# A change to a kernel

A Trainium2 kernel in raw Bass. Each change is traced through the code before it is run; then its result is given, and at the end why.

## The inputs

From the reference program:

~~~python
D_MODEL = 1024
BATCH = 1
SEQ = 1024
DEPTH = 1
GLA_HEADS = 4
GLA_DV = D_MODEL // GLA_HEADS
GLA_DK = GLA_DV // 2
GLA_RANK = 16
GLA_TAU = 16.0
GLA_CHUNK = 64
SWA_HD = 64
SWA_HEADS = D_MODEL // SWA_HD
SWA_KV_HEADS = 2
SWA_WINDOW = 128
ROPE_DIM = SWA_HD // 4
ROPE_THETA = 500000.0
D_FF = 2816
CONV_W = 3
N_BRANCH = 2
LN_EPS = 1e-5
RMS_EPS = 1e-6
ALPHA = (2.0 * DEPTH) ** 0.25
BETA = (8.0 * DEPTH) ** -0.25
N_MOD = 6
SPLITS = (
    GLA_HEADS * GLA_DK,
    GLA_HEADS * GLA_DK,
    GLA_HEADS * GLA_DV,
    GLA_HEADS * GLA_DV,
    GLA_RANK,
    SWA_HEADS * SWA_HD,
    SWA_KV_HEADS * SWA_HD,
    SWA_KV_HEADS * SWA_HD,
    N_BRANCH * D_MODEL,
)
D_IN = sum(SPLITS)
SPLIT_POINTS = tuple(int(v) for v in np.cumsum(SPLITS)[:-1])
_first_inputs = first_inputs
_narrow_inputs = first_inputs
DEPTH_2 = 2
GRID_W = 64
CTX_LEN = 256
N_EVEN = (DEPTH_2 + 1) // 2
N_ODD = DEPTH_2 // 2
NORM_EPS = 1e-6
ROPE_BASE = 10000.0
RET_HEADS = 8
RET_HD = 64
RWKV_HEADS = 8
def setup_inputs(seed=0):
    out = dict(first_inputs(seed))
    for name, value in second_inputs(seed + 1).items():
        if name != "x":
            out[name + "_2"] = value
    return out
def setup_inputs(seed=0):
    import zlib
    import numpy as np
    out = dict(_drawn_inputs(seed))
    spreads = {}
    factors = {}
    for name, (base, spread) in spreads.items():
        noise = np.random.default_rng([zlib.crc32(name.encode()), seed]).standard_normal(out[name].shape)
        drawn = base * np.exp(spread * noise) if base else spread * noise
        out[name] = __import__('jax').numpy.asarray(drawn.astype(out[name].dtype))
    for name, factor in factors.items():
        out[name] = (out[name] * factor).astype(out[name].dtype)
    return out
~~~

## The kernel

This version passes the check below. Parts that the changes do not touch are left out, as marked.

~~~python
import math
from collections import namedtuple
from contextlib import ExitStack, contextmanager
import numpy as np
import concourse.bass as bass
from concourse import mybir
F32 = mybir.dt.float32
I32 = mybir.dt.int32
U32 = mybir.dt.uint32
F32R = mybir.dt.float32r
ALU = mybir.AluOpType
ACT = mybir.ActivationFunctionType
AX_X = mybir.AxisListType.X
P = 128
D = 1024
KC = D // P
SEQ = 1024
NT = SEQ // P
CTX = 256
NTC = CTX // P
ALL = CTX + SEQ
NTA = ALL // P
# ... lines 23 to 25 left out
DMA = 16
@contextmanager
def stage(nc, name, *signals):
    sems = {s: nc.alloc_semaphore(f"{name}_{s}") for s in signals}
    with ExitStack() as mem:
        def sb(label, shape, dt=F32):
            return mem.enter_context(nc.sbuf_tensor(f"{name}_{label}", shape, dt))
        def ps(label, shape=(P, 512), dt=F32):
            return mem.enter_context(nc.psum_tensor(f"{name}_{label}", list(shape), dt))
        with nc.Block() as block:
            yield block, namedtuple("Signals", signals)(**sems), sb, ps
    nc.clear_and_free_semaphores(list(sems.values()))
    nc.all_engine_barrier()
def rows(start, n=P):
    return bass.ds(start, n)
def col_view(vec):
    return vec.rearrange("(k p) -> p k", p=P)
def ada_stage(nc, jobs):
    W = 512
    for n, (cs, w, b, out) in enumerate(jobs):
        M, N = len(cs), w.shape[1]
# ... lines 47 to 50 left out
            bias = sb("bias", [M, N])
# ... lines 52 to 107 left out
def gemm_stage(nc, name, hi, lo, kc, ntiles, w, out, width=512):
    N = w.shape[1]
# ... lines 110 to 117 left out
    half = ntiles // 2
# ... lines 119 to 127 left out
        def strips(eng, body, behind=None):
# ... lines 129 to 150 left out
            def load(st, par, col, wd):
                if not isinstance(st, int) or st >= 2:
                    if split:
                        sp.wait_ge(s.lo_done, st - 1)
                    else:
                        sp.wait_ge(s.mm, (st - 1) * ntiles)
                sp.dma_start(w_buf[:, par, :, :wd], w_v[:, :, bass.ds(col, wd)]).then_inc((s.w_even, s.w_odd)[par], DMA)
# ... lines 158 to 177 left out
            def body(st, par, col, wd):
                if not isinstance(st, int) or st >= 2:
                    eng.wait_ge(s.out_even if par == 0 else s.out_odd, (st - par) * (DMA // 2))
                for t in range(which, ntiles, 2):
                    bank = (par * ntiles + t) % nb
                    eng.wait_ge(s.mm, st * ntiles + t + 1)
                    if which == 0:
                        op = eng.activation(o_buf[:, par, t, :wd], acc[bank][:, :wd], ACT.Copy)
                    else:
                        op = eng.tensor_copy(o_buf[:, par, t, :wd], acc[bank][:, :wd])
                    op.then_inc(free, 1)
# ... lines 189 to 232 left out
    stored = (s.g_out0, s.g_out1, s.g_out2, s.g_out3)
    w_v = w.rearrange("(k p) n -> p k n", p=P)
    chunks, units = len(strips) * KC, len(plan)
    first = [min(u for u in range(units) if plan[u].strip == st) for st in range(len(strips))] + [units]
# ... lines 237 to 239 left out
    def load(eng, c):
        if c < chunks:
            col, wd = strips[c // KC]
            if c >= RAW:
                eng.wait_ge(s.g_lo, c - RAW + 1)
            eng.dma_start(raw[:, c % RAW, :wd], w_v[:, c % KC, col:col + wd]).then_inc(raw_in[c % RAW], DMA)
# ... lines 246 to 261 left out
        wd, bank, tt = strips[st][1], acc[u % 2], slice(tok, tok + P)
# ... lines 263 to 291 left out
    def all_landed(eng, upto=units):
# ... lines 293 to 296 left out
def norm_stage(nc, name, ident, src, row0, ntiles, hT, tok0, norm=None, scale=None, shift=None, weight=None,
               res=None, gate=None, alpha=1.0, affine=None, keep=None, final=None, res_row0=0):
    eps2 = 1e-5 if norm == "ln" else 1e-6
    with stage(nc, name, "rows_in", "x_even", "x_odd", "r_even", "r_odd", "gated", "x_free", "chain", "xn", "turned", "ps_free", "var", "std", "kept_even", "kept_odd", "cols") as (block, s, sb, ps):
# ... lines 301 to 303 left out
        g_row = sb("g_row", [P, D]) if affine else None
# ... lines 305 to 317 left out
        def _(act):
# ... lines 319 to 330 left out
            with act.Fori(0, ntiles // 2) as i:
                for par in range(2):
# ... lines 333 to 335 left out
                    if norm and final is None:
                        act.wait_ge(s.turned, 2 * i + par + 1)
                        for k in range(KC):
                            bank = 2 * par + k // 4
                            op = act.activation(hT[:, k, bass.ds(i * (2 * P) + (tok0 + par * P), P)],
                                                acc[bank][:, (k % 4) * P:(k % 4 + 1) * P], ACT.Identity,
                                                scale=cols[:, 0, k:k + 1], bias=cols[:, 1, k:k + 1])
# ... lines 343 to 379 left out
        def _(pe):
            if norm and final is None:
                pe.sem_inc(s.ps_free, 2)
                with pe.Fori(0, ntiles // 2) as i:
                    for par in range(2):
                        pe.wait_ge(s.xn, 2 * i + par + 1)
                        pe.wait_ge(s.ps_free, 2 * i + par + 1)
                        for k in range(KC):
                            bank = 2 * par + k // 4
# ... lines 389 to 450 left out
C_Q, C_K, C_V, C_R, C_LR, C_QB, C_GA, C_GB = 0, 512, 1024, 2048, 3072, 3088, 4368, 5392
GH, GDK, GDV, CH = 4, 128, 256, 64
# ... lines 453 to 455 left out
def project_stage(nc, name, ident, parts, w, tiles, kinds, hi=None, lo=None, gates=None, alpha=1.0, affine=None, norm="rms", final=None):
# ... lines 457 to 462 left out
    with stage(nc, name, "const", "cols", "w_even", "w_odd", "w_hi", "w_lo", "x_even", "x_odd", "silu", "gated", "turned", "y_hi", "y_lo", "mm", "r_out", "r_free",
# ... lines 464 to 474 left out
        g_row = sb("g_row", [P, D]) if affine else None
# ... lines 476 to 492 left out
        def in_order(step):
            step("turn", 0)
            for t in range(n + 1):
                if t + 1 < n:
                    step("turn", t + 1)
                if t:
                    step("norm", t - 1)
                if t < n:
                    step("mult", t)
                if t:
                    step("back", t - 1)
# ... lines 504 to 590 left out
        def _(act):
# ... lines 592 to 601 left out
            def silu(t):
# ... lines 603 to 608 left out
            def step(what, t):
                if what == "turn":
                    for hf in range(2):
# ... lines 612 to 614 left out
                        act.activation(y_hi[:, t % 2, hf * 4:hf * 4 + 4], by_chunk(pt[hf]), ACT.Copy).then_inc(s.y_hi, 1)
# ... lines 616 to 618 left out
                if what == "norm":
                    for q in range(n_norms):
                        act.wait_ge(s.var, t * n_norms + q + 1)
                        act.activation(rstd[:, 0:1], rstd[:, 1:2], ACT.Sqrt).then_inc(s.std, 1)
                if what == "mult":
                    silu(t + 2)
                    for hf in range(2):
# ... lines 626 to 628 left out
                        act.activation(r[:, hf * 512:(hf + 1) * 512], acc[t % 2][hf][:], ACT.Copy).then_inc(s.r_out, 1)
                if what == "back" and hi is not None:
# ... lines 631 to 636 left out
                    for k in range(KC):
                        act.activation(h[:, k, :], pb[k // 4][:, (k % 4) * P:(k % 4 + 1) * P], ACT.Identity,
                                       scale=cols[:, m, 0, k:k + 1], bias=cols[:, m, 1, k:k + 1])
                    act.drain()
                    act.sem_inc(s.h, 1)
                    act.activation(hi[:, :, rows(tiles[t].row)], h[:], ACT.Copy).then_inc(s.h_hi, 1)
# ... lines 643 to 646 left out
        def _(dve):
            def gated(t):
                if gates and t < n:
                    dve.wait_ge(s.silu, t + 1)
                    dve.tensor_tensor(x[:, t % 2], x[:, t % 2], z[:, t % 2], ALU.mult).then_inc(s.gated, 1)
            def weights(k):
                dve.wait_ge(s.w_hi, k + 1)
                dve.tensor_tensor(w_lo[:, k], raw[:, k % 2], w_hi[:, k], ALU.subtract).then_inc(s.w_lo, 1)
# ... lines 655 to 664 left out
            def norm_of(src_t, dst_t, kind, eps, nth):
# ... lines 666 to 670 left out
                if kind == "rms":
                    dve.scalar_tensor_tensor(rstd[:, 1:2], mv[:, 0:1], mv[:, 0:1], mv[:, 1:2], ALU.mult, ALU.add)
                    dve.drain()
                    dve.tensor_scalar(rstd[:, 1:2], rstd[:, 1:2], eps, None, ALU.add).then_inc(s.var, 1)
                else:
                    dve.tensor_scalar(rstd[:, 1:2], mv[:, 1:2], eps, None, ALU.add).then_inc(s.var, 1)
                dve.wait_ge(s.std, nth + 1)
# ... lines 678 to 684 left out
            def step(what, t):
                if what == "turn":
                    for hf in range(2):
                        dve.wait_ge(s.y_hi, 2 * t + hf + 1)
                        dve.tensor_tensor(y_lo[:, t % 2, hf * 4:hf * 4 + 4], by_chunk(pt[hf]), y_hi[:, t % 2, hf * 4:hf * 4 + 4], ALU.subtract).then_inc(s.y_lo, 1)
# ... lines 690 to 693 left out
                if what == "mult":
                    gated(t + 2)
                if what == "norm":
# ... lines 697 to 702 left out
                    if affine:
                        norm_of(xt, xt, "ln", 1e-5, t * n_norms)
                        dve.tensor_tensor(xt, xt, g_row[:], ALU.mult)
# ... lines 706 to 711 left out
                            dve.wait_ge(s.back, t)
                        if final is not None:
                            dve.wait_ge(kept(t - 1), stores(t - 1))
                    norm_of(xt, xn[:], norm, 1e-5 if norm == "ln" else 1e-6, t * n_norms + n_norms - 1)
                    if final is not None:
                        dve.tensor_tensor(xn[:], xn[:], f_row[:], ALU.mult)
                        dve.drain()
                    dve.sem_inc(s.xn, 1)
                if what == "back" and hi is not None:
                    dve.wait_ge(s.h_hi, t + 1)
                    dve.tensor_tensor(lo[:, :, rows(tiles[t].row)], h[:], hi[:, :, rows(tiles[t].row)], ALU.subtract).then_inc(s.h_lo, 1)
            gated(0)
            gated(1)
            in_order(step)
def gla_tables():
    j, i = np.arange(P)[:, None], np.arange(P)[None, :]
    same = (j // CH) == (i // CH)
    prefix = (same & (j <= i)).astype(np.float32) / 16.0
    suffix = (same & (j > i)).astype(np.float32) / 16.0
# ... lines 731 to 988 stand in the diff
TWO_PI = 2.0 * math.pi
PI_1 = 6.28125
PI_2 = float(np.float32(TWO_PI - PI_1))
PI_3 = float(np.float32(TWO_PI - PI_1 - float(np.float32(TWO_PI - PI_1))))
ROUND = 12582912.0
PI_LIM = 3.1415925
def swa_tables():
    q, k = np.arange(P)[:, None], np.arange(P)[None, :]
    prev = np.where(k > q, 0.0, NEG)
    cur = np.where(k <= q, 0.0, NEG)
    mask = np.concatenate([prev, cur], 1).astype(np.float32)
    first = np.concatenate([np.full((P, P), NEG), cur], 1).astype(np.float32)
    freq = (500000.0 ** (-(np.arange(0, 16, 2, dtype=np.float32) / 16))).astype(np.float32)
    return mask, first, np.tile(freq, NT)[None, :]
def reduced_sine(dve, out, ang, turns, quarter):
    dve.tensor_scalar(turns, ang, 1.0 / TWO_PI, quarter, ALU.mult, ALU.add)
    dve.drain()
    dve.tensor_scalar(turns, turns, ROUND, None, ALU.add)
    dve.drain()
    dve.tensor_scalar(turns, turns, ROUND, None, ALU.subtract)
# ... lines 1009 to 1021 left out
IN_STRIPS = cut(C_QB, C_GA, QB_STRIPS) + cut(C_GA, C_GB + D, 5) + cut(0, C_QB, 7)
# ... lines 1023 to 1026 left out
def in_stage(nc, ident, src, shift_scale, w_in, P1, pos, sinks, t_mask, t_first, t_freq, YB, conds, mods):
    with stage(nc, "g_in", "cond", "silu", "rows_in", "cols_T", "cols", "in_even", "in_odd", "var", "std", "xn", "in_T", "h", "h_hi", "h_lo",
               "m_even", "m_odd", "mb0", "mb1", "mb2", "mb3", "m_acc", "m_mm", "m_res", "m_out_even", "m_out_odd", "const", "init", "arg", "table", "x_even", "x_odd", "roped", "turned", "qkT", "scores", "s_free",
               "neg_max", "probs", "p_turned", "p_copied", "pv", "y", "stored", *G_SIGNALS) as (block, s, sb, ps):
        G = 4
        hi = sb("hi", [P, KC, SEQ], F32R)
        lo = sb("lo", [P, KC, SEQ], F32R)
        gemm = gemm_units(s, sb, ps, hi, lo, w_in, IN_STRIPS,
                          [Unit(st, t * P, P1[t * P:(t + 1) * P, c:c + wd]) for st, (c, wd) in enumerate(IN_STRIPS) for t in range(NT)])
# ... lines 1036 to 1043 left out
        mask = sb("mask", [P, 1, 256])
# ... lines 1045 to 1048 left out
        qT = sb("qT", [P, 8, P])
        kT = sb("kT", [P, 2, 2, P])
# ... lines 1051 to 1070 left out
        ones = sb("ones", [P, 1])
        pt = ps("pt", [P, 8, P])
        pS = ps("pS", [P, 4, 256])
        po = ps("po", [P, 2 * G, SHD])
        pm = ps("pm", [P, 2, MOD_W])
        x_in = sc[:].rearrange("p a h k -> p a (h k)")
        xn, h = pT[:, 0].rearrange("p c t -> p (c t)"), pT[:, 1]
        def in_order(norm, turn_in, unit, step, mod):
            norm(0)
            norm(1)
            turn_in(0)
            for u in range(gemm.units):
                if u + 2 < NT:
                    norm(u + 2)
                if u + 1 < NT:
                    turn_in(u + 1)
                unit(u)
                v = u - SWA_FROM
                if 0 <= v < NT * SWA_STEPS:
                    step(v // SWA_STEPS, v % SWA_STEPS)
                if u >= MOD_FROM:
                    mod(u - MOD_FROM)
# ... lines 1093 to 1165 left out
        def _(pe):
# ... lines 1167 to 1182 left out
            def weigh(t, q):
# ... lines 1184 to 1186 left out
                for h in range(4):
                    hd = 4 * q + h
                    kv, slot = hd // 8, (h % 2) * 2 + h // 2
# ... lines 1190 to 1240 left out
        def _(act):
# ... lines 1242 to 1293 left out
            def first(t):
# ... lines 1295 to 1565 left out
        kv = sb("kv", [P, NTA, 2, 4, HD])
        run = sb("run", [P, 2, 2, 4, HD])
        qT = sb("qT", [P, 4, P])
        kT = sb("kT", [P, 4, P])
        qd = sb("qd", [P, 2, 2, 4, P])
        am = sb("am", [P, 2, 2, 4, P])
        sq = sb("sq", [P, HN, HD])
        ss = sb("ss", [P, HN])
        rs = sb("rs", [P, HN, 1])
# ... lines 1575 to 1577 left out
        pq = ps("pq", [P, 4, P])
        pk = ps("pk", [P, 4, P])
        pa = [ps(f"pa{i}", [P, 4, P]) for i in range(2)]
        po = ps("po", [P, HN, HD])
# ... lines 1582 to 1597 left out
        def later(t, least=1):
# ... lines 1599 to 1871 left out
    def in_order(part):
        for what, n in order():
            if what != "slot":
                part(what, n)
                continue
            for k in share(n, FILTER_SLOTS, NT):
                part("scale", k)
                if k + 1 < NT:
                    part("filter", k + 1)
            for k in share(n - SPEC_FROM, SPEC_SLOTS, UNITS):
                if k:
                    part("spec_out", k - 1)
                part("spec", k)
# ... lines 1885 to 1898 left out
        sq = sb("sq", [P, HN, HD])
        ss = sb("ss", [P, HN, 1])
# ... lines 1901 to 1988 left out
            def part(what, t):
                par = t % 2
                if what == "dots":
                    pool.wait_ge(s.k_done, t + 1)
                    tile, done = slice(t * P, (t + 1) * P), (s.stored_even, s.stored_odd)[par]
                    pool.dma_start(PC[tile, 1024:1536], okk[:, par]).then_inc(done, DMA)
                    pool.dma_start(PC[tile, 1536:], dots[:, par]).then_inc(done, DMA)
                    pool.dma_start(PD[:, tile, :].rearrange("d p n -> p d n"), od[:, par].rearrange("p d a n -> p d (a n)")).then_inc(done, DMA)
                if what == "spec_out":
                    pool.wait_ge(s.s_out, t + 1)
                    fr, o, n = t // 4, t // 2 % 2, t % 2
                    pool.dma_start(KS[o, fr * P:(fr + 1) * P, n * 2 * HYW:(n + 1) * 2 * HYW], so[:, par].rearrange("p a c -> p (a c)")).then_inc((s.ks_even, s.ks_odd)[par], DMA)
# ... lines 2001 to 2212 left out
        before = (j < t) if d == 0 else (j > t)
        mid = (j < 64) if d == 0 else (j >= 64)
# ... lines 2215 to 2228 left out
def rwkv_stage(nc, ident, PC, PD, t_sums, t_ends, t_pairs, t_level, t_eye16, AD, TD, RW):
# ... lines 2230 to 2233 left out
    halves = [slice(0, HD), slice(HD, P)]
    BY_TILE = [(h + 4 * (g ^ turn), g) for turn in range(2) for h in range(HN // 2) for g in range(2)]
    PERIOD = (("inv_out", 0), ("right", -1), ("X2_out", -1), ("tri_in", 1), ("T2", -1), ("keep", -1), ("solve0", 1), ("solve1", 1), ("inv_in", 0),
              ("right_out", -1), ("T2_out", -1), ("turn1", 2), ("turn1_out", 2), ("turn0", 2), ("X0", 0), ("X0_out", 0), ("u", -1), ("turn0_out", 2),
              ("pairs0", 2), ("T0", 0), ("solve2", 1), ("pairs1", 2), ("u_out", -1), ("pairs0_out", 2), ("load_in", 3), ("pairs2", 2),
              ("T0_out", 0), ("out", -1), ("pairs1_out", 2), ("solve3", 1), ("pairs3", 2), ("pairs2_out", 2), ("late_keys", 2), ("X1", 0),
              ("m", -1), ("sums", 3), ("flip", 1), ("pairs3_out", 2), ("load_v", 2), ("scale", 0), ("X1_out", 0), ("out_out", -1), ("sums_out", 3),
              ("m_out", -1), ("T1", 0), ("late", 3), ("late_out", 3), ("T1_out", 0), ("weigh", 3), ("tri_out", 2), ("X2", 0))
# ... lines 2242 to 2244 left out
    def in_order(part):
        for at in range(-3, UNITS + 1):
            for what, ahead in PERIOD:
                n = at + ahead
                if 0 <= n < UNITS:
                    part(what, n, n // 2, n % 2)
# ... lines 2251 to 2256 left out
    with stage(nc, "rwkv", "const", "init", "in_f", "in_b", "v_f", "v_b", "gsum", "exps", "late", "ew", "turned0", "turned1", "turned_out", "cleared", "amat", "a_out", "mc",
# ... lines 2258 to 2274 left out
        kT = sb("kT", [P, 4, P])
# ... lines 2276 to 2281 left out
        T = sb("T", [P, HN, HD])
# ... lines 2283 to 2357 left out
            def part(what, n, i, d):
                if what == "late_keys":
                    pool.wait_ge((s.in_f, s.in_b)[d], (i + 1) * (3 * DMA))
                    pool.wait_ge(s.exps, 2 * n + 2)
                    wait(pool, s.m_mm, n - 3)
                    pool.tensor_tensor(lat[:, n % 4, 0], xd[:, d, 2], ex[:, 3], ALU.mult)
                    pool.tensor_tensor(lat[:, n % 4, 1], xd[:, d, 1], ex[:, 3], ALU.mult)
                    pool.drain()
                    pool.sem_inc(s.late, 1)
                if what == "out_out":
                    pool.wait_ge(s.o_out, n + 1)
                    pool.dma_start(RW[d, tokens(i, d), :], O[:, d]).then_inc((s.stored_f, s.stored_b)[d], DMA)
# ... lines 2370 to 2630 left out
        sq = sb("sq", [P, HN, HD])
        mean = sb("mean", [P, HN, 1])
        var = sb("var", [P, HN, 1])
        y = sb("y", [P, 2, 512])
        arrived = lambda eng, i, par: eng.wait_ge((s.x_even, s.x_odd)[par], i * (5 * DMA) + 5 * DMA)
# ... lines 2636 to 2639 left out
            def load(i, par):
                t = rows(i * (2 * P) + par * P)
                done = (s.x_even, s.x_odd)[par]
                if not isinstance(i, int):
                    sp.wait_ge(s.y_done, 2 * i + (par - 1))
                for d in range(2):
                    sp.dma_start(x[:, par, d], RW[d, t, :]).then_inc(done, DMA)
                sp.dma_start(v[:, par].rearrange("p h d -> p (h d)"), PC[t, 512:1024]).then_inc(done, DMA)
                sp.dma_start(dot[:, par, :, 0], PC[t, 1536:1536 + HN]).then_inc(done, DMA)
                sp.dma_start(z[:, par], U2[t, U_WZ:U_SHIFT]).then_inc(done, DMA)
# ... lines 2650 to 2736 left out
    decay = np.exp(-t * deltas).astype(np.float32)
    th = math.pi * ((np.outer(n, 2 * np.arange(HALF) + 1)) % 4096) / 2048
    both = np.stack([np.cos(th), np.sin(th)], 1).astype(np.float32)
    both = both.reshape(NT // 2, P, 2, 2, FCH, P)
# ... lines 2741 to 2744 left out
    before, behind = np.ones((P, NT), np.float32), np.ones((P, NT), np.float32)
    before[0, 0] = 0.0
# ... lines 2747 to 2770 left out
        bias = sb("bias", [HR, 512])
        pt = ps("pt")
        pb = ps("pb")
        def in_order(unit, step, bias_step):
            for u in range(gemm.units):
                unit(u)
                if KC <= u < KC + 2 * NB_STEPS and u % 2 == 0:
                    bias_step((u - KC) // 2)
                v = u - SC_FROM
                if 0 <= v < NT * SC_STEPS:
                    step(v // SC_STEPS, v % SC_STEPS)
# ... lines 2782 to 3042 left out
        kT = sb("kT", [P, HP * ALL])
        qT = sb("qT", [P, HP * SEQ + GRID_C])
        vc = sb("vc", [P, NTC, 512])
        vl = sb("vl", [P, 2 * NT, 512])
        bias = sb("bias", [P, HP * NR, GRID_C])
# ... lines 3048 to 3213 left out
    prefix, suffix, causal = gla_tables()
    mask, first, freq = swa_tables()
# ... lines 3216 to 3218 left out
    feats, decay, fwd, inv = hyena_tables()
# ... lines 3220 to 3250 left out
    P1 = scratch("P1", SEQ, T["w_in"].shape[2])
    YB, Y1, X1, D1, X2 = (scratch(n, SEQ, D) for n in ("YB", "Y1", "X1", "D1", "X2"))
# ... lines 3253 to 3270 left out
    with nc.sbuf_tensor("ident", [P, P], F32) as ident:
# ... lines 3272 to 3323 left out
~~~

## The check

Each version is built for the chip and then run in the instruction-level simulator with its race detector on. The run must end, and the outputs must be finite and agree with the reference within bounds. A version can fail by a data race, a semaphore race, a deadlock, NaN or inf, wrong values, a read of memory that it has not written, or a refusal by the build. The simulator fills memory that was never written with NaN and refuses most reads of bytes that still belong to an earlier tile.

## Change 1, to the kernel above

~~~diff
--- before.py
+++ after.py
@@ -731,258 +731,293 @@
     causal = np.tile((same & (j <= i)).astype(np.uint32), (1, GH))
     return prefix, suffix, causal
 def gla_stage(nc, ident, P1, w_lr, b_lr, norm_g, t_prefix, t_suffix, t_causal, YB, Y1):
-    with stage(nc, "gla", "const", "init", "x_even", "x_odd", "lrT", "lrT_c", "z", "abs", "ln1", "g", "turned", "gsum", "dmid",
-               "e_cum", "e_mid", "gla_ops", "scoresT", "masked", "kv", "state", "o_done", "sq", "var", "std", "e_gate", "gb_even", "gb_odd", "b_gate", "b_free", "y", "stored") as (block, s, sb, ps):
-        x_all = sb("x_all", [P, 2, C_QB])
+    PERIOD = (("mask", 0), ("state_a", 0), ("gsum", 1), ("turn_q", 1), ("dmid", 1), ("exp", 1), ("attend", 0), ("kv_b", 0),
+              ("mid", 1), ("gates", 0), ("silu", 1), ("ops", 1), ("turn_k", 1), ("square", 0), ("var", 0), ("state_b", 0), ("kmid", 1),
+              ("scores", 1), ("kv_a", 1), ("y", 0), ("out", 0), ("load", 3))
+    def in_order(part):
+        for t in range(-1, NT):
+            for what, later in PERIOD:
+                if 0 <= t + later < NT:
+                    part(what, t + later)
+    with stage(nc, "gla", "const", "init", "lr_in", "x0", "x1", "x2", "ga_even", "ga_odd", "gb_even", "gb_odd", "lrT", "lrT_c", "z",
+               "ln", "g", "qT", "kT", "gcum", "cum_out", "gsuf", "e_cum", "dmid", "e_mid", "ops", "kmid", "scores", "masked", "kv", "state", "o_done",
+               "sq", "var", "std", "e_gate", "gated", "b_gate", "b_free", "y", "stored_even", "stored_odd") as (block, s, sb, ps):
+        x_all = sb("x_all", [P, 3, C_LR])
         ga = sb("ga", [P, 2, D])
-        wlr = sb("wlr", [16, 512])
-        blr = sb("blr", [1, 512])
-        ones = sb("ones", [1, P])
+        gb = sb("gb", [P, 2, D])
+        yb = sb("yb", [P, 2, D])
+        lr = sb("lr", [P, NT, 16])
+        lrT = sb("lrT", [17, SEQ])
+        wlr = sb("wlr", [17, 512])
         g_row = sb("g_row", [P, GH, GDV])
         prefix = sb("prefix", [P, P])
         suffix = sb("suffix", [P, P])
         causal = sb("causal", [P, GH * P], U32)
-        lrT = sb("lrT", [16, P])
-        za = sb("za", [P, 512])
-        g = sb("g", [P, 512])
+        za = sb("za", [P, NT, 512])
+        g = sb("g", [P, NT, 512])
         dmid = sb("dmid", [P, GH * 2, CH])
         mid = sb("mid", [P, GH * 2, 1])
-        e_cum = sb("e_cum", [P, 512])
+        e_cum = sb("e_cum", [P, 2, 512])
         e_suf = sb("e_suf", [P, 512])
         e_up = sb("e_up", [P, 512])
         e_dn = sb("e_dn", [P, 512])
         qmid = sb("qmid", [P, 512])
         kmid = sb("kmid", [P, 512])
-        qz = sb("qz", [P, 2, GH, P])
-        kout = sb("kout", [P, 512])
-        am = sb("am", [P, 512])
-        S0 = sb("S0", [P, GH, GDV])
-        S1 = sb("S1", [P, GH, GDV])
+        qz = sb("qz", [P, 2, 2, GH, P])
+        kout = sb("kout", [P, 2, 512])
+        am = sb("am", [P, 2, 512])
+        S = sb("S", [P, 3, GH, GDV])
         sq = sb("sq", [P, GDV])
         ss = sb("ss", [P, GH])
         rs = sb("rs", [P, GH])
-        eg = sb("eg", [P, 2, D])
-        y = sb("y", [P, GH, GDV])
-        gb = sb("gb", [P, 2, D])
-        yb = sb("yb", [P, 2, D])
-        pz = ps("pz")
-        pq = ps("pq")
-        pk = ps("pk")
-        pg = ps("pg", [P, 1024])
-        po = ps("po", [P, GH, GDV])
-        pl = ps("pl")
+        eg = sb("eg", [P, 2, 2, D])
+        y = sb("y", [P, 2, GH, GDV])
+        bank = [ps(f"b{n}") for n in range(8)]
+        head = lambda first, h: bank[first + h // 2][:, h % 2 * GDV:(h % 2 + 1) * GDV]
+        def x_in(eng, t):
+            eng.wait_ge((s.x0, s.x1, s.x2)[t % 3], (t // 3 + 1) * DMA)
         @block.sync
         def _(sp):
-            sp.dma_start(wlr[:], w_lr).then_inc(s.const, DMA)
-            sp.dma_start(blr[:], b_lr.rearrange("(a n) -> a n", a=1)).then_inc(s.const, DMA)
+            def part(what, t):
+                if what != "load":
+                    return
+                if t >= 3:
+                    sp.wait_ge(s.kv, 2 * (t - 3) + 2)
+                    sp.wait_ge(s.gated, t - 2)
+                sp.dma_start(x_all[:, t % 3], P1[t * P:(t + 1) * P, 0:C_LR]).then_inc((s.x0, s.x1, s.x2)[t % 3], DMA)
+            sp.dma_start(lr[:], P1[:, C_LR:C_LR + 16].rearrange("(t p) r -> p t r", p=P)).then_inc(s.lr_in, DMA)
+            sp.dma_start(wlr[0:16], w_lr).then_inc(s.const, DMA)
+            sp.dma_start(wlr[16:17], b_lr.rearrange("(a n) -> a n", a=1)).then_inc(s.const, DMA)
             sp.dma_start(prefix[:], t_prefix).then_inc(s.const, DMA)
             sp.dma_start(suffix[:], t_suffix).then_inc(s.const, DMA)
+            part("load", 0)
             sp.dma_start(causal[:], t_causal).then_inc(s.const, DMA)
             for h in range(GH):
                 sp.dma_start(g_row[:, h, :], norm_g.partition_broadcast(P)).then_inc(s.const, DMA)
-            def load(i, par):
-                if not isinstance(i, int):
-                    sp.wait_ge(s.y, 2 * i + (par - 1))
-                tile = rows(i * (2 * P) + par * P)
-                sp.dma_start(x_all[:, par], P1[tile, 0:C_QB]).then_inc((s.x_even, s.x_odd)[par], DMA)
-                sp.dma_start(ga[:, par], P1[tile, C_GA:C_GB]).then_inc((s.x_even, s.x_odd)[par], DMA)
-                if not isinstance(i, int):
-                    sp.wait_ge(s.b_free, 2 * i + (par - 1))
-                sp.dma_start(gb[:, par], P1[tile, C_GB:C_GB + D]).then_inc((s.gb_even, s.gb_odd)[par], DMA)
-                sp.dma_start(yb[:, par], YB[tile, :]).then_inc((s.gb_even, s.gb_odd)[par], DMA)
-            load(0, 0)
-            load(0, 1)
-            with sp.Fori(1, NT // 2) as i:
-                load(i, 0)
-                load(i, 1)
+            part("load", 1)
+            in_order(part)
         @block.gpsimd
         def _(pool):
-            with pool.Fori(0, NT // 2) as i:
-                for par in range(2):
-                    t = 2 * i + par
+            def load(t):
+                par, tile = t % 2, slice(t * P, (t + 1) * P)
+                if t >= 2:
+                    pool.wait_ge(s.e_gate, t - 1)
+                pool.dma_start(ga[:, par], P1[tile, C_GA:C_GB]).then_inc((s.ga_even, s.ga_odd)[par], DMA)
+                pool.dma_start(gb[:, par], P1[tile, C_GB:C_GB + D]).then_inc((s.gb_even, s.gb_odd)[par], DMA)
+                pool.dma_start(yb[:, par], YB[tile, :]).then_inc((s.gb_even, s.gb_odd)[par], DMA)
+            def part(what, t):
+                par = t % 2
+                if what == "out":
                     pool.wait_ge(s.b_gate, t + 1)
                     pool.tensor_tensor(yb[:, par], yb[:, par], gb[:, par], ALU.mult)
                     pool.drain()
                     pool.wait_ge(s.y, t + 1)
-                    yf = y[:].rearrange("p h v -> p (h v)")
+                    yf = y[:, par].rearrange("p h v -> p (h v)")
                     pool.tensor_tensor(yf, yf, yb[:, par], ALU.add)
                     pool.drain()
-                    pool.sem_inc(s.b_free, 1)
-                    pool.dma_start(Y1[rows(i * (2 * P) + par * P), :], yf).then_inc(s.stored, DMA)
-            pool.wait_ge(s.stored, NT * DMA)
-        def arrived(eng, t, par):
-            eng.wait_ge((s.x_even, s.x_odd)[par], (t - par) * DMA + 2 * DMA)
+                    pool.dma_start(Y1[t * P:(t + 1) * P, :], yf).then_inc((s.stored_even, s.stored_odd)[par], DMA)
+                    if t + 2 < NT:
+                        load(t + 2)
+            load(0)
+            load(1)
+            in_order(part)
+            pool.wait_ge(s.stored_even, NT // 2 * DMA)
+            pool.wait_ge(s.stored_odd, NT // 2 * DMA)
         @block.tensor
         def _(pe):
+            def part(what, t):
+                x, par = x_all[:, t % 3], t % 2
+                if what == "gsum":
+                    if t == 0:
+                        pe.wait_ge(s.g, 2)
+                    else:
+                        pe.wait_ge(s.g, NT)
+                        pe.wait_ge(s.dmid, t)
+                        pe.wait_ge(s.e_cum, t)
+                    for h in range(GH):
+                        op = pe.matmul(bank[1][:, h * P:(h + 1) * P], g[:, t, h * P:(h + 1) * P], prefix[:], start=True, stop=True)
+                    op.then_inc(s.gcum, 1)
+                    pe.matmul(bank[0][:], suffix[:], g[:, t], start=True, stop=True).then_inc(s.gsuf, 1)
+                if what == "turn_q":
+                    x_in(pe, t)
+                    if t == 0:
+                        pe.wait_ge(s.g, 3)
+                    else:
+                        pe.wait_ge(s.ops, t)
+                    for h in range(GH):
+                        op = pe.transpose(bank[2][:, h * P:(h + 1) * P], x[:, C_Q + h * P:C_Q + (h + 1) * P], ident[:])
+                    op.then_inc(s.qT, 1)
+                if what == "turn_k":
+                    if t == 0:
+                        pe.wait_ge(s.g, 4)
+                    else:
+                        pe.wait_ge(s.masked, t)
+                    for h in range(GH):
+                        op = pe.transpose(bank[3][:, h * P:(h + 1) * P], x[:, C_K + h * P:C_K + (h + 1) * P], ident[:])
+                    op.then_inc(s.kT, 1)
+                if what == "scores":
+                    pe.wait_ge(s.kmid, t + 1)
+                    for h in range(GH):
+                        op = pe.matmul(bank[3][:, h * P:(h + 1) * P], kmid[:, h * P:(h + 1) * P], qmid[:, h * P:(h + 1) * P], start=True, stop=True)
+                    op.then_inc(s.scores, 1)
+                if what in ("kv_a", "kv_b"):
+                    half = slice(0, CH) if what == "kv_a" else slice(CH, P)
+                    if what == "kv_b":
+                        pe.wait_ge(s.state, 2 * t + 1)
+                    elif t == 0:
+                        pe.wait_ge(s.g, 6)
+                    else:
+                        pe.wait_ge(s.state, 2 * t)
+                    for h in range(GH):
+                        op = pe.matmul(head(4, h), kout[half, par, h * P:(h + 1) * P], x[half, C_V + h * GDV:C_V + (h + 1) * GDV], start=True, stop=True)
+                    op.then_inc(s.kv, 1)
+                if what == "attend":
+                    pe.wait_ge(s.masked, t + 1)
+                    pe.wait_ge(s.state, 2 * t + 1)
+                    if t == 0:
+                        pe.wait_ge(s.g, NT)
+                    else:
+                        pe.wait_ge(s.y, t)
+                    for h in range(GH):
+                        pe.matmul(head(6, h), am[:, par, h * P:(h + 1) * P], x[:, C_V + h * GDV:C_V + (h + 1) * GDV], start=True, stop=False)
+                        pe.matmul(head(6, h), qz[:, par, 0, h, :], S[:, 2 * t % 3, h, :], start=False, stop=False)
+                        op = pe.matmul(head(6, h), qz[:, par, 1, h, :], S[:, (2 * t + 1) % 3, h, :], start=False, stop=True)
+                    op.then_inc(s.o_done, 1)
+            pe.wait_ge(s.lr_in, DMA)
+            for t in range(NT):
+                op = pe.transpose(bank[6 + t // 4][:16, t % 4 * P:(t % 4 + 1) * P], lr[:, t], ident[:])
+            op.then_inc(s.lrT, 1)
+            pe.wait_ge(s.lrT_c, 1)
             pe.wait_ge(s.const, 9 * DMA)
-            pe.wait_ge(s.init, 1)
-            def turn(t, par):
-                x = x_all[:, par]
-                arrived(pe, t, par)
-                pe.transpose(pl[:16, :P], x[:, C_LR:C_LR + 16], ident[:]).then_inc(s.lrT, 1)
-                for h in range(GH):
-                    pe.transpose(pq[:, h * P:(h + 1) * P], x[:, C_Q + h * P:C_Q + (h + 1) * P], ident[:])
-                for h in range(GH):
-                    op = pe.transpose(pk[:, h * P:(h + 1) * P], x[:, C_K + h * P:C_K + (h + 1) * P], ident[:])
-                op.then_inc(s.turned, 1)
-            def gate(t):
-                pe.wait_ge(s.lrT_c, t + 1)
-                pe.matmul(pz[:], lrT[:], wlr[:], start=True, stop=False)
-                pe.matmul(pz[:], ones[:], blr[:], start=False, stop=True).then_inc(s.z, 1)
-            def attend(t, par, more):
-                x = x_all[:, par]
-                pe.wait_ge(s.g, t + 1)
-                for h in range(GH):
-                    pe.matmul(pg[:, h * P:(h + 1) * P], g[:, h * P:(h + 1) * P], prefix[:], start=True, stop=True)
-                pe.matmul(pg[:, 512:], suffix[:], g[:], start=True, stop=True).then_inc(s.gsum, 1)
-                pe.wait_ge(s.gla_ops, t + 1)
-                for h in range(GH):
-                    op = pe.matmul(pz[:, h * P:(h + 1) * P], kmid[:, h * P:(h + 1) * P], qmid[:, h * P:(h + 1) * P], start=True, stop=True)
-                op.then_inc(s.scoresT, 1)
-                for h in range(GH):
-                    op = pe.matmul(pg[:, h * GDV:(h + 1) * GDV], kout[:CH, h * P:(h + 1) * P], x[:CH, C_V + h * GDV:C_V + (h + 1) * GDV], start=True, stop=True)
-                op.then_inc(s.kv, 1)
-                if more:
-                    turn(t + 1, 1 - par)
-                pe.wait_ge(s.masked, t + 1)
-                if more:
-                    gate(t + 1)
-                pe.wait_ge(s.state, 2 * t + 1)
-                if not isinstance(t, int) or t:
-                    pe.wait_ge(s.y, t)
-                for h in range(GH):
-                    pe.matmul(po[:, h, :], am[:, h * P:(h + 1) * P], x[:, C_V + h * GDV:C_V + (h + 1) * GDV], start=True, stop=False)
-                    pe.matmul(po[:, h, :], qz[:, 0, h, :], S0[:, h, :], start=False, stop=False)
-                    op = pe.matmul(po[:, h, :], qz[:, 1, h, :], S1[:, h, :], start=False, stop=True)
-                op.then_inc(s.o_done, 1)
-                for h in range(GH):
-                    op = pe.matmul(pg[:, h * GDV:(h + 1) * GDV], kout[CH:, h * P:(h + 1) * P], x[CH:, C_V + h * GDV:C_V + (h + 1) * GDV], start=True, stop=True)
-                op.then_inc(s.kv, 1)
-            turn(0, 0)
-            gate(0)
-            attend(0, 0, True)
-            attend(1, 1, True)
-            with pe.Fori(1, NT // 2 - 1) as i:
-                for par in range(2):
-                    attend(2 * i + par, par, True)
-            attend(NT - 2, 0, True)
-            attend(NT - 1, 1, False)
+            for t in range(NT):
+                pe.matmul(bank[t][:], lrT[:, t * P:(t + 1) * P], wlr[:], start=True, stop=True).then_inc(s.z, 1)
+            in_order(part)
         @block.scalar
         def _(act):
-            def low_rank(t):
-                act.wait_ge(s.lrT, t + 1)
-                act.activation(lrT[:], pl[:16, :P], ACT.Copy).then_inc(s.lrT_c, 1)
-            def log_gate(t):
+            def part(what, t):
+                par = t % 2
+                if what == "exp":
+                    act.wait_ge(s.gcum, t + 1)
+                    if t >= 2:
+                        act.wait_ge(s.state, 2 * t - 2)
+                    act.activation(e_cum[:, par], bank[1][:], ACT.Exp).then_inc(s.cum_out, 1)
+                    act.wait_ge(s.gsuf, t + 1)
+                    if t:
+                        act.wait_ge(s.ops, t)
+                    act.activation(e_suf[:], bank[0][:], ACT.Exp).then_inc(s.e_cum, 1)
+                if what == "mid":
+                    act.wait_ge(s.dmid, t + 1)
+                    if t:
+                        act.wait_ge(s.kmid, t)
+                    act.activation(e_up[:], dmid[:], ACT.Exp)
+                    act.activation(e_dn[:], dmid[:], ACT.Exp, scale=-1.0).then_inc(s.e_mid, 1)
+                if what == "silu":
+                    x_in(act, t)
+                    if t >= 2:
+                        act.wait_ge(s.y, t - 1)
+                    act.activation(eg[:, par, 0], x_all[:, t % 3, C_R:C_R + D], ACT.Silu)
+                    act.wait_ge((s.ga_even, s.ga_odd)[par], (t // 2 + 1) * DMA)
+                    act.activation(eg[:, par, 1], ga[:, par], ACT.Sigmoid).then_inc(s.e_gate, 1)
+                    act.wait_ge((s.gb_even, s.gb_odd)[par], (t // 2 + 1) * (2 * DMA))
+                    act.activation(gb[:, par], gb[:, par], ACT.Sigmoid).then_inc(s.b_gate, 1)
+                if what == "square":
+                    act.wait_ge(s.o_done, t + 1)
+                    if t:
+                        act.wait_ge(s.y, t)
+                    for h in range(GH):
+                        act.activation(sq[:], head(6, h), ACT.Square, accum_out=ss[:, h:h + 1])
+                        act.drain()
+                    act.sem_inc(s.sq, 1)
+                    act.wait_ge(s.var, t + 1)
+                    act.activation(rs[:], ss[:], ACT.Sqrt).then_inc(s.std, 1)
+            act.wait_ge(s.init, 1)
+            act.wait_ge(s.lrT, 1)
+            for n in range(2):
+                op = act.activation(lrT[0:16, n * 512:(n + 1) * 512], bank[6 + n][:16], ACT.Copy)
+            op.then_inc(s.lrT_c, 1)
+            for t in range(NT):
                 act.wait_ge(s.z, t + 1)
-                act.activation(za[:], pz[:], ACT.Abs)
-                act.drain()
-                act.activation(za[:], za[:], ACT.Exp, scale=-1.0)
-                act.drain()
-                act.activation(za[:], za[:], ACT.Ln, bias=1.0).then_inc(s.ln1, 1)
-            def body(t, par, more):
-                act.wait_ge(s.gsum, t + 1)
-                act.activation(e_cum[:], pg[:, :512], ACT.Exp)
-                act.activation(e_suf[:], pg[:, 512:], ACT.Exp).then_inc(s.e_cum, 1)
-                act.wait_ge(s.dmid, t + 1)
-                act.activation(e_up[:], dmid[:], ACT.Exp)
-                act.activation(e_dn[:], dmid[:], ACT.Exp, scale=-1.0).then_inc(s.e_mid, 1)
-                if more:
-                    low_rank(t + 1)
-                arrived(act, t, par)
-                if not isinstance(t, int) or t:
-                    act.wait_ge(s.y, t)
-                act.activation(eg[:, 0], x_all[:, par, C_R:C_R + D], ACT.Sigmoid)
-                act.activation(eg[:, 1], ga[:, par], ACT.Sigmoid).then_inc(s.e_gate, 1)
-                act.wait_ge((s.gb_even, s.gb_odd)[par], (t - par) * DMA + 2 * DMA)
-                act.activation(gb[:, par], gb[:, par], ACT.Sigmoid).then_inc(s.b_gate, 1)
-                if more:
-                    log_gate(t + 1)
-                act.wait_ge(s.o_done, t + 1)
-                for h in range(GH):
-                    act.activation(sq[:], po[:, h, :], ACT.Square, accum_out=ss[:, h:h + 1])
-                    act.drain()
-                act.sem_inc(s.sq, 1)
-                act.wait_ge(s.var, t + 1)
-                act.activation(rs[:], ss[:], ACT.Sqrt).then_inc(s.std, 1)
-            low_rank(0)
-            log_gate(0)
-            body(0, 0, True)
-            body(1, 1, True)
-            with act.Fori(1, NT // 2 - 1) as i:
-                for par in range(2):
-                    body(2 * i + par, par, True)
-            body(NT - 2, 0, True)
-            body(NT - 1, 1, False)
+                act.activation(za[:, t], bank[t][:], ACT.Abs)
+            act.drain()
+            halves = [za[:, n * NT // 2:(n + 1) * NT // 2] for n in range(2)]
+            for v in halves:
+                act.activation(v, v, ACT.Exp, scale=-1.0)
+            act.drain()
+            for v in halves:
+                act.activation(v, v, ACT.Ln, bias=1.0).then_inc(s.ln, 1)
+            in_order(part)
         @block.vector
         def _(dve):
-            dve.memset(ones[:], 1.0)
-            dve.memset(S0[:], 0.0)
+            scale = float(GDK) ** -0.5
+            def part(what, t):
+                x, par = x_all[:, t % 3], t % 2
+                if what == "dmid":
+                    dve.wait_ge(s.cum_out, t + 1)
+                    cum = bank[1][:].rearrange("p (c j) -> p c j", j=CH)
+                    dve.tensor_copy(mid[:], cum[:, :, CH // 2 - 1:CH // 2])
+                    dve.drain()
+                    dve.tensor_tensor(dmid[:], cum, mid[:].broadcast_to([P, 2 * GH, CH]), ALU.subtract).then_inc(s.dmid, 1)
+                if what == "ops":
+                    x_in(dve, t)
+                    dve.wait_ge(s.e_cum, t + 1)
+                    dve.wait_ge(s.qT, t + 1)
+                    if t >= 2:
+                        dve.wait_ge(s.o_done, t - 1)
+                    q4 = bank[2][:].rearrange("p (h c j) -> p h c j", h=GH, c=2)
+                    e4 = e_cum[:, par].rearrange("p (h c j) -> p h c j", h=GH, c=2)
+                    for c in range(2):
+                        dve.scalar_tensor_tensor(qz[:, par, c, :, c * CH:(c + 1) * CH], q4[:, :, c, :], scale, e4[:, :, c, :], ALU.mult, ALU.mult)
+                    dve.tensor_tensor(kout[:, par], x[:, C_K:C_K + 512], e_suf[:], ALU.mult)
+                    dve.wait_ge(s.e_mid, t + 1)
+                    dve.scalar_tensor_tensor(qmid[:], bank[2][:], scale, e_up[:], ALU.mult, ALU.mult)
+                    dve.drain()
+                    dve.sem_inc(s.ops, 1)
+                if what == "kmid":
+                    dve.wait_ge(s.kT, t + 1)
+                    dve.tensor_tensor(kmid[:], bank[3][:], e_dn[:], ALU.mult).then_inc(s.kmid, 1)
+                if what == "mask":
+                    dve.wait_ge(s.const, 9 * DMA)
+                    dve.wait_ge(s.scores, t + 1)
+                    dve.copy_predicated(am[:, par], causal[:], bank[3][:]).then_inc(s.masked, 1)
+                if what in ("state_a", "state_b"):
+                    n = 2 * t + (what == "state_b")
+                    if t:
+                        dve.wait_ge(s.o_done, t)
+                    dve.wait_ge(s.kv, n + 1)
+                    for h in range(GH):
+                        last = h * P + n % 2 * CH + CH - 1
+                        op = dve.scalar_tensor_tensor(S[:, (n + 1) % 3, h, :], S[:, n % 3, h, :], e_cum[:, par, last:last + 1], head(4, h), ALU.mult, ALU.add)
+                    op.then_inc(s.state, 1)
+                    dve.drain()
+                if what == "gates":
+                    dve.wait_ge(s.e_gate, t + 1)
+                    dve.tensor_tensor(eg[:, par, 1], eg[:, par, 1], g_row[:].rearrange("p h v -> p (h v)"), ALU.mult)
+                    dve.drain()
+                    dve.tensor_tensor(eg[:, par, 0], eg[:, par, 0], eg[:, par, 1], ALU.mult).then_inc(s.gated, 1)
+                if what == "var":
+                    dve.wait_ge(s.sq, t + 1)
+                    dve.tensor_scalar(ss[:], ss[:], 1.0 / GDV, 1e-6, ALU.mult, ALU.add).then_inc(s.var, 1)
+                if what == "y":
+                    dve.wait_ge(s.std, t + 1)
+                    dve.reciprocal(rs[:], rs[:])
+                    dve.drain()
+                    if t >= 2:
+                        dve.wait_ge((s.stored_even, s.stored_odd)[par], t // 2 * DMA)
+                    for h in range(GH):
+                        op = dve.scalar_tensor_tensor(y[:, par, h, :], head(6, h), rs[:, h:h + 1], eg[:, par, 0, h * GDV:(h + 1) * GDV], ALU.mult, ALU.mult)
+                    op.then_inc(s.y, 1)
+                    dve.drain()
+            dve.memset(lrT[:], 1.0)
+            dve.drain()
+            dve.sem_inc(s.init, 1)
+            dve.memset(S[:, 0], 0.0)
             dve.memset(qz[:], 0.0)
             dve.memset(am[:], 0.0)
             dve.drain()
-            dve.sem_inc(s.init, 1)
-            dve.wait_ge(s.const, 9 * DMA)
-            def decay(t):
-                dve.wait_ge(s.ln1, t + 1)
-                dve.scalar_tensor_tensor(g[:], pz[:], 0.0, za[:], ALU.min, ALU.subtract).then_inc(s.g, 1)
-            def body(t, par, more=True):
-                x = x_all[:, par]
-                arrived(dve, t, par)
-                dve.wait_ge(s.e_cum, t + 1)
-                cum = pg[:, :512].rearrange("p (c j) -> p c j", j=CH)
-                dve.tensor_copy(mid[:], cum[:, :, CH // 2 - 1:CH // 2])
-                dve.drain()
-                dve.tensor_tensor(dmid[:], cum, mid[:].broadcast_to([P, 2 * GH, CH]), ALU.subtract).then_inc(s.dmid, 1)
-                dve.wait_ge(s.turned, t + 1)
-                scale = float(GDK) ** -0.5
-                q4 = pq[:].rearrange("p (h c j) -> p h c j", h=GH, c=2)
-                e4 = e_cum[:].rearrange("p (h c j) -> p h c j", h=GH, c=2)
-                for c in range(2):
-                    dve.scalar_tensor_tensor(qz[:, c, :, c * CH:(c + 1) * CH], q4[:, :, c, :], scale, e4[:, :, c, :], ALU.mult, ALU.mult)
-                dve.tensor_tensor(kout[:], x[:, C_K:C_K + 512], e_suf[:], ALU.mult)
-                dve.wait_ge(s.e_mid, t + 1)
-                dve.scalar_tensor_tensor(qmid[:], pq[:], scale, e_up[:], ALU.mult, ALU.mult)
-                dve.tensor_tensor(kmid[:], pk[:], e_dn[:], ALU.mult)
-                dve.drain()
-                dve.sem_inc(s.gla_ops, 1)
-                dve.wait_ge(s.init, 1)
-                dve.wait_ge(s.scoresT, t + 1)
-                dve.copy_predicated(am[:], causal[:], pz[:])
-                dve.drain()
-                dve.sem_inc(s.masked, 1)
-                for c, (old, new) in enumerate(((S0, S1), (S1, S0))):
-                    dve.wait_ge(s.kv, 2 * t + c + 1)
-                    for h in range(GH):
-                        last = h * P + c * CH + CH - 1
-                        dve.scalar_tensor_tensor(new[:, h, :], old[:, h, :], e_cum[:, last:last + 1], pg[:, h * GDV:(h + 1) * GDV], ALU.mult, ALU.add)
-                    dve.drain()
-                    dve.sem_inc(s.state, 1)
-                if more:
-                    decay(t + 1)
-                dve.wait_ge(s.e_gate, t + 1)
-                dve.tensor_tensor(eg[:, 0], eg[:, 0], x[:, C_R:C_R + D], ALU.mult)
-                dve.tensor_tensor(eg[:, 1], eg[:, 1], g_row[:].rearrange("p h v -> p (h v)"), ALU.mult)
-                dve.drain()
-                dve.tensor_tensor(eg[:, 0], eg[:, 0], eg[:, 1], ALU.mult)
-                dve.wait_ge(s.sq, t + 1)
-                dve.tensor_scalar(ss[:], ss[:], 1.0 / GDV, 1e-6, ALU.mult, ALU.add).then_inc(s.var, 1)
-                dve.wait_ge(s.std, t + 1)
-                dve.reciprocal(rs[:], rs[:])
-                dve.drain()
-                if not isinstance(t, int) or t:
-                    dve.wait_ge(s.stored, t * DMA)
-                for h in range(GH):
-                    dve.scalar_tensor_tensor(y[:, h, :], po[:, h, :], rs[:, h:h + 1], eg[:, 0, h * GDV:(h + 1) * GDV], ALU.mult, ALU.mult)
-                dve.drain()
-                dve.sem_inc(s.y, 1)
-            decay(0)
-            body(0, 0)
-            body(1, 1)
-            with dve.Fori(1, NT // 2 - 1) as i:
-                for par in range(2):
-                    body(2 * i + par, par)
-            body(NT - 2, 0)
-            body(NT - 1, 1, more=False)
+            for t in range(NT):
+                dve.wait_ge(s.ln, 2 * t // NT + 1)
+                dve.scalar_tensor_tensor(g[:, t], bank[t][:], 0.0, za[:, t], ALU.min, ALU.subtract).then_inc(s.g, 1)
+            in_order(part)
 SH, SHD, SKV = 16, 64, 2
 NEG = -1.0e30
 ROPE_F = 8
~~~

### Trace

1. The diff, in order.
   - Head: adds a `PERIOD` schedule, `in_order`, a new semaphore list, three `x_all` slots of `C_LR` columns, two slots for `e_cum`, `qz`, `kout`, `am`, `eg` and `y`, three `S` slots, whole-sequence `za`, `g` and `lrT`, and eight one-bank PSUM tensors.
   - sync: `lr` load, bias as row 16 of `wlr`, x loads.
   - gpsimd: `ga`/`gb`/`yb` loads, output add, store.
   - tensor: 8 transposes, 8 gate matmuls, then the schedule on banks 0-7.
   - scalar: batched Abs/Exp/Ln; exp, mid, silu, square.
   - vector: memsets, `g`, then the schedule.

2. Space.
   - PSUM: eight `[P, 512]` fp32 tensors of 2 KiB each fill exactly 8 banks.
   - SBUF, main terms in bytes: x_all 36864, ga/gb/yb 24576, za and g 32768, S 12288, eg 16384, y 8192, qz 8192. With the rest the total is about 178,750, or 175 KiB, against about 208 KiB usable in the Trainium skill's SBUF page. `ident` adds 512, so it fits.

3. Prologue writers.
   - Does row 16 of `lrT` hold ones? `dve.memset(lrT[:], 1.0)`, drain, `init`; ACT waits `init`, then overwrites rows 0:16 only. PE waits `lrT_c`, which covers the memset through ACT.
   - `wlr[16:17]` is filled by a DMA counted in `const`: wlr, bias, prefix, suffix and causal make 5, and four `g_row` make 9, matching `9 * DMA`.
   - K=17 gives z plus bias in one product, as the removed `ones` matmul did.

4. Prologue banks.
   - Transposes fill banks 6 and 7 and inc once at the end. ACT copies both before `lrT_c`, and gate matmuls 6 and 7 come after that wait.
   - `ln` reaches 1 for tiles 0-3 and 2 for tiles 4-7. `2 * t // NT + 1` gives 1 at t=3 and 2 at t=4. All Abs reads precede, so ACT and DVE do not meet in a bank.
   - Reuse: gsum(0) takes banks 0 and 1 at `g`≥2, turn_q(0) bank 2 at 3, turn_k(0) bank 3 at 4, kv_a(0) banks 4-5 at 6, attend(0) banks 6-7 at 8. Each count is last bank index plus one.

5. Steady banks, with t=3.
   - gsum(3) waits `dmid`≥3 and `e_cum`≥3, so both readers of bank 1 and the reader of bank 0 for tile 2 are done. dmid waits `cum_out`, so the ACT and DVE reads of bank 1 are apart.
   - Bank 2: `ops`≥3. Bank 3: `masked`≥3, and scores(3) waits `kmid`≥4, after the kT read.
   - Banks 4-5: kv_a(3) waits `state`≥6 and kv_b(3) waits 7.
   - Banks 6-7: attend(3) waits `y`≥3; DVE's y(3) reads only after `std`, which follows the ACT squares. No bank has two engines at once.

6. State rotation: does a new state land on one still being read? state_a(3), n=6, writes slot 1; attend(2) reads slots 4%3=1 and 5%3=2. The wait `o_done`≥3 closes it. state_b(3), n=7, writes slot 2, under the same wait. attend(3) reads slots 0 and 1, and slot 0 is next written by state_a(4), which waits `o_done`≥4. At t=0 slot 0 is the drained memset and slots 1 and 2 are written before reading.

7. `x_all` slots.
   - Sync issues load(0) and load(1); periods -1 to 4 issue 2 to 7.
   - load(3) waits `kv`≥2 and `gated`≥1. PE order is attend(0), kv_b(0), kv_a(1), so `kv`=2 means kv_b(0). The skill's TensorE page states matmuls finish in program order, so attend's V reads are done too.
   - DVE's K read in ops(0) precedes kv_a(0) through `kmid`. ACT's `C_R` read precedes `e_gate`, hence `gated`.
   - Every engine waiting on x0 has passed its wait by then, so the count is not ambiguous.

8. Two-slot and single buffers.
   - `kout[par]` at ops(3): its last reader is kv_b(1), which follows attend(1), so `o_done`≥2 alone is insufficient. state_b(1) on DVE already waited `kv`≥4, in period 1, before ops(3) in period 2.
   - `am` at mask(3): `scores`≥4 comes after attend(2) on PE, and so after attend(1).
   - `qmid` and `kmid`: mask(2) waited `scores`≥3 first. `e_up`/`e_dn`: `kmid`≥t. `e_suf`: `ops`≥t. `dmid`: ops(t-1) waited `e_mid`.
   - `e_cum` at exp(3): `state`≥4 is state_b(1).

9. Gates and output.
   - silu(3) waits `y`≥2, so y(1) has released `eg`.
   - load(3) in out(1) waits `e_gate`≥2 for `ga`; `gb` and `yb` are last used by Pool instructions drained before it.
   - `gb_odd` needs (3//2+1)*32=64, two DMAs for each of tiles 1 and 3, so yb has landed as well.
   - y(3) waits `stored_odd`≥16, the store of tile 1. Tail waits are 64 each, four stores per parity.

10. Same-engine hazards on DVE, where the skill says DRAIN between ops is not visibility. mid to dmid has a drain, the two gate products have one between them, reciprocal has one, and each state ends in one. The last gates product reaches y(7) across state_b's drain. In-place `ss` is passed by `var`/`std`, and `ss` is rewritten after `y`≥t.

11. Deadlock, period t. ACT runs exp, mid, silu of t+1, then square(t). PE runs gsum and turn_q of t+1, attend and kv_b of t, then turn_k, scores and kv_a of t+1. DVE's var(t) needs square(t), which needs attend(t), which needs `masked` and state_a from the front of DVE's period. scores(t+1) needs kmid(t+1), after state_b(t), whose kv_b(t) is earlier on PE. No wait closes a cycle. In the last period the t+1 parts vanish and the order still holds; gsum for t>0 needs only `g`=8, reached in the prologue.

12. Values and legality. `Silu` replaces sigmoid times x, the same function, and the skill lists it for ScalarE. Pool touches SBUF only, each two-tensor DVE op has at most one PSUM input, and transposes and matmuls stay in one bank. Accumulation groups in attend finish per head before the next `start=True` in that bank.

13. Weighing. No fault is established. The riskiest access is the `kout[par]` overwrite in ops, since `o_done` does not cover kv_b; the earlier `dve.wait_ge(s.kv, n + 1)` in state_b closes it. A pass is expected; the remaining doubt is the Silu table's accuracy and surrounding allocations in omitted lines.

Verdict before the run: it passes the check (chance of passing: 88 in 100).

### Result

The version passed the check. It also gave the right result on a Trainium2 chip.

## Why change 1 passed

A near version failed with a data race:

~~~text
PsumBankConflict: PSUM bank conflict (core 0): Activation READ(gla_b1) and the earlier DVE READ(gla_b1) both use PSUM bank 1, partitions 0-31, and nothing orders them: the earlier instruction is DVE instruction #1188 and engine Activation is only synchronized with DVE instructions through #1181.
Prior Instruction I-9820 : DVE TensorCopy wait:S[gla_gcum]>=1 out=[dt.float32@gla_mid_set:[[8, 128], [1, 8]]] in=[dt.float32@gla_b1_set+31:[[512, 128], [64, 8]]] 
Current Instruction I-9562 : ACT Activation wait:S[gla_gcum]>=1 out=[dt.float32@gla_e_cum_set:[[1024, 128], [1, 512]]] in=[dt.float32@gla_b1_set:[[512, 128], [1, 512]], 0, 1, 0] func=ActivationFunctionType.Exp 
~~~

From that version to this one:

~~~diff
--- before.py
+++ after.py
@@ -741,5 +741,5 @@
                     part(what, t + later)
     with stage(nc, "gla", "const", "init", "lr_in", "x0", "x1", "x2", "ga_even", "ga_odd", "gb_even", "gb_odd", "lrT", "lrT_c", "z",
-               "ln", "g", "qT", "kT", "gcum", "gsuf", "e_cum", "dmid", "e_mid", "ops", "kmid", "scores", "masked", "kv", "state", "o_done",
+               "ln", "g", "qT", "kT", "gcum", "cum_out", "gsuf", "e_cum", "dmid", "e_mid", "ops", "kmid", "scores", "masked", "kv", "state", "o_done",
                "sq", "var", "std", "e_gate", "gated", "b_gate", "b_free", "y", "stored_even", "stored_odd") as (block, s, sb, ps):
         x_all = sb("x_all", [P, 3, C_LR])
@@ -901,5 +901,5 @@
                     if t >= 2:
                         act.wait_ge(s.state, 2 * t - 2)
-                    act.activation(e_cum[:, par], bank[1][:], ACT.Exp)
+                    act.activation(e_cum[:, par], bank[1][:], ACT.Exp).then_inc(s.cum_out, 1)
                     act.wait_ge(s.gsuf, t + 1)
                     if t:
@@ -953,5 +953,5 @@
                 x, par = x_all[:, t % 3], t % 2
                 if what == "dmid":
-                    dve.wait_ge(s.gcum, t + 1)
+                    dve.wait_ge(s.cum_out, t + 1)
                     cum = bank[1][:].rearrange("p (c j) -> p c j", j=CH)
                     dve.tensor_copy(mid[:], cum[:, :, CH // 2 - 1:CH // 2])
~~~

The new schedule could most easily have broken at PSUM bank 1. PE writes the cumulative gate sums there, and both ACT (`act.activation(e_cum[:, par], bank[1][:], ACT.Exp)`) and DVE (`dve.tensor_copy(mid[:], cum[:, :, CH // 2 - 1:CH // 2])`, then the `dmid` subtraction) read it. Here the Exp increments `cum_out` and DVE waits `dve.wait_ge(s.cum_out, t + 1)`, so DVE reads only after ACT's read has completed. `gsum` rewrites the bank only after `dmid` reaches t.

The near version gave DVE `dve.wait_ge(s.gcum, t + 1)`. Its message shows instruction I-9820, the `mid` copy, and I-9562, the Exp, both waiting `S[gla_gcum]>=1`, with nothing ordering the two reads of `gla_b1`. The replaced kernel had the same pair of reads on `pg`; its `dve.wait_ge(s.e_cum, t + 1)` came after both ACT reads.

The deciding rule is in the message and in the Trainium skill's PSUM page: two engines on one bank and quadrant collide, two reads included. That page measures a ScalarE read against a VectorE read raising the error in 20 of 20 executes. The near version on a chip: not run. This version passed there.

The trace in hindsight. Step 5 decided it: it orders the ACT and DVE reads of bank 1 through `cum_out`, the pair the near version's message names. Step 13 calls the `kout[par]` overwrite the riskiest access; its closure by state_b's `kv`≥4 recounts correctly, though the printed failure lay at bank 1.

One false statement, in step 11: "gsum for t>0 needs only `g`=8". The code also has `pe.wait_ge(s.dmid, t)` and `pe.wait_ge(s.e_cum, t)`, as step 5 itself says. Both are met in the previous period, so the deadlock finding stands.

The remaining counts hold, among them 9 `const` DMAs, slots 1 and 2 for `S`, 64 on `gb_odd` and 178,752 bytes. The pass settles the doubts over Silu accuracy and the allocations in omitted lines.

To carry over. When a rewrite moves a PSUM reader to an earlier signal, check every other engine that reads the same bank after that signal: two reads also need an order, by bank and quadrant.
